# A change to a kernel

A Trainium2 kernel in raw Bass. Each change is traced through the code before it is run; then its result is given, and at the end why.

## The inputs

From the reference program:

~~~python
D_MODEL = 1024
BATCH = 1
SEQ = 1024
DEPTH = 1
DEC_BATCH = 8
DEC_SEQ = 1
PAST_LEN = 1024
PAGE_SIZE = 128
DA_HEADS = 4
DA_QK_DIM = 64
DA_V_DIM = 2 * DA_QK_DIM
FX_HEADS = 8
FX_DIM = 64
DA_Q_COLS = DA_HEADS * 2 * DA_QK_DIM
DA_K_COLS = DA_HEADS * 2 * DA_QK_DIM
DA_V_COLS = DA_HEADS * DA_V_DIM
FX_COLS = FX_HEADS * FX_DIM
D_IN = DA_Q_COLS + DA_K_COLS + DA_V_COLS + 3 * FX_COLS + FX_HEADS
MIX_WIDTH = DA_HEADS * DA_V_DIM + FX_HEADS * FX_DIM
D_FF = 2816
CONV_W = 3
ROPE_THETA = 10000.0
Q_BLOCK = 128
NORM_EPS = 1e-6
kernel_name = "hymba_diff_fox_convffn_step"
_drawn_inputs = setup_inputs
def setup_inputs(seed: int = 0) -> dict:
    key = jax.random.key(seed)
    ks = iter(jax.random.split(key, 40))
    f32 = jnp.float32
    nrm = lambda shape, s=1.0: jax.random.normal(next(ks), shape, f32) * s
    n_pages = PAST_LEN // PAGE_SIZE
    n_pool = (DEC_BATCH * n_pages * 5) // 4
    perm = jax.random.permutation(next(ks), n_pool)[:DEC_BATCH * n_pages]
    page_table = perm.reshape(DEC_BATCH, n_pages).astype(jnp.int32)
    return {
        "x_prompt": nrm((BATCH, SEQ, D_MODEL)),
        "x_sample": nrm((DEC_BATCH, DEC_SEQ, D_MODEL)),
        "cache_diff_k": nrm((DEPTH, n_pool, PAGE_SIZE, DA_HEADS, 2 * DA_QK_DIM)),
        "cache_diff_v": nrm((DEPTH, n_pool, PAGE_SIZE, DA_HEADS, DA_V_DIM)),
        "cache_fox_k": nrm((DEPTH, n_pool, PAGE_SIZE, FX_HEADS, FX_DIM)),
        "cache_fox_v": nrm((DEPTH, n_pool, PAGE_SIZE, FX_HEADS, FX_DIM)),
        "cache_fox_logf": jax.nn.log_sigmoid(3.0 + nrm((DEPTH, n_pool, PAGE_SIZE, FX_HEADS))),
        "state_ffn_conv": nrm((DEPTH, DEC_BATCH, CONV_W - 1, D_FF)),
        "page_table": page_table,
        "attn_pre_g": 1.0 + nrm((DEPTH, D_MODEL), 0.02),
        "w_in": nrm((DEPTH, D_MODEL, D_IN), D_MODEL ** -0.5),
        "b_f": 3.0 + nrm((DEPTH, FX_HEADS), 0.1),
        "lam_q1": nrm((DEPTH, DA_QK_DIM), 0.1),
        "lam_k1": nrm((DEPTH, DA_QK_DIM), 0.1),
        "lam_q2": nrm((DEPTH, DA_QK_DIM), 0.1),
        "lam_k2": nrm((DEPTH, DA_QK_DIM), 0.1),
        "subln_g": 1.0 + nrm((DEPTH, DA_V_DIM), 0.02),
        "w_o": nrm((DEPTH, MIX_WIDTH, D_MODEL), MIX_WIDTH ** -0.5),
        "attn_post_g": 1.0 + nrm((DEPTH, D_MODEL), 0.02),
        "ffn_pre_g": 1.0 + nrm((DEPTH, D_MODEL), 0.02),
        "w_gate": nrm((DEPTH, D_MODEL, D_FF), D_MODEL ** -0.5),
        "w_up": nrm((DEPTH, D_MODEL, D_FF), D_MODEL ** -0.5),
        "conv_w": nrm((DEPTH, CONV_W, D_FF), CONV_W ** -0.5),
        "conv_b": nrm((DEPTH, D_FF), 0.02),
        "w_down": nrm((DEPTH, D_FF, D_MODEL), D_FF ** -0.5),
        "ffn_post_g": 1.0 + nrm((DEPTH, D_MODEL), 0.02),
    }
def setup_inputs(seed=0):
    import zlib
    import numpy as np
    out = dict(_drawn_inputs(seed))
    spreads = {}
    factors = {'lam_q2': 8.0,
     'subln_g': 3.59,
     'attn_post_g': 3.51,
     'ffn_pre_g': 2.781,
     'conv_b': 5.025,
     'ffn_post_g': 16.997,
     'cache_fox_logf': 2.99}
    for name, (base, spread) in spreads.items():
        noise = np.random.default_rng([zlib.crc32(name.encode()), seed]).standard_normal(out[name].shape)
        drawn = base * np.exp(spread * noise) if base else spread * noise
        out[name] = __import__('jax').numpy.asarray(drawn.astype(out[name].dtype))
    for name, factor in factors.items():
        out[name] = (out[name] * factor).astype(out[name].dtype)
    return out
~~~

## The kernel

This version passes the check below. Parts that the changes do not touch are left out, as marked.

~~~python
import math
from contextlib import ExitStack
import numpy as np
import concourse.bass as bass
from concourse import mybir
F32 = mybir.dt.float32
F32R = mybir.dt.float32r
BF16 = mybir.dt.bfloat16
I32 = mybir.dt.int32
ALU = mybir.AluOpType
ACT = mybir.ActivationFunctionType
AX = mybir.AxisListType.X
P = 128
D = 1024
KC = D // P
SEQ = 1024
NT = SEQ // P
DB = 8
TOK = SEQ + DB
THIRD = TOK // 3
PAGES = 8
PAST = PAGES * P
NPOOL = DB * PAGES * 5 // 4
MAPS = 8
HD = 64
GRP = MAPS * HD
# ... lines 27 to 30 left out
SCALE = HD ** -0.5
NEG = -1e37
THETA = 10000.0
LO_ROW = 32
QA, KA, QF, KF, VA, VF = range(6)
# ... lines 36 to 38 left out
C_ID, C_MASK, C_SUFFIX, C_ONES, C_HM, C_SELB, C_SIGN, C_ROPE, C_SELH = (
    0, 128, 256, 384, 512, 1024, 1032, 1040, 1040 + 9 * P)
C_END = C_SELH + MAPS * P
def shape_constants():
# ... lines 43 to 51 left out
    c[:, C_HM:C_HM + GRP] = np.where(diff[:, None], (col[None, :] // P) == (m[:, None] // 2),
                                     (col[None, :] // HD) == m[:, None])
    c[:, C_SIGN] = ~diff | (m % 2 == 0)
    c[:, C_SIGN + 1] = diff & (m % 2 == 1)
    c[:, C_SELB:C_SELB + DB] = (i[:, None] % HD // MAPS) == np.arange(DB)[None, :]
    half = HD // 2
    inv = np.float32(THETA) ** (-np.arange(half, dtype=np.float32) / np.float32(half))
    for t in range(NT + 1):
        pos = (t * P + i if t < NT else np.full(P, PAST)).astype(np.float32)
        ang = (pos[:, None] * inv[None, :]).astype(np.float32).astype(np.float64)
        at = C_ROPE + t * P
        c[:, at:at + half] = c[:, at + half:at + HD] = np.cos(ang)
# ... lines 64 to 71 stand in the diff
        self.nc, self.base, self.n, self.made = nc, base, 0, {}
    def at(self, off, name, cols, dt=F32):
        assert off + (2 if dt == BF16 else 4) * cols <= 212800, (name, off + 4 * cols)
        key = (off, name, cols, dt)
        if key not in self.made:
            self.made[key] = self._make(off, name, cols, dt)
        return self.made[key]
    def _make(self, off, name, cols, dt):
        self.n += 1
        return self.nc.alloc_sbuf_tensor_at(f"{name}_{self.n}", [P, cols], dt, offset=self.base + off)
def view(tensor, **dims):
    names = list(dims)
    return tensor[:, :].rearrange("p (%s) -> p %s" % (" ".join(names), " ".join(names)),
                             **{n: dims[n] for n in names[:-1]})
HT_BYTES = 4 * KC * TOK
R_HI, R_LO = 0, HT_BYTES
R_ID = 2 * HT_BYTES + 512
R_SMALL = R_ID + 512
R_F = R_SMALL + 256
R_PT = R_F + 864
# ... lines 92 to 98 stand in the diff
R_ROPE = R_ZS - 4 * (KC * P + (NT + 1) * P)
R_TMP = R_ROPE - 8 * GRP
def project(nc, io, place):
    ht_hi = view(place.at(R_HI, "ht_hi", KC * TOK, F32R), k=KC, t=TOK)
    ht_lo = view(place.at(R_LO, "ht_lo", KC * TOK, F32R), k=KC, t=TOK)
    ht_hi_f = ht_hi.bitcast(F32)
    ident = place.at(R_ID, "ident", P)
# ... lines 106 to 124 left out
    scores = place.at(o, "scores", DB * PAGES * 16); o += 4 * DB * PAGES * 16
# ... lines 126 to 133 left out
    sem = lambda n: io["ctx"].enter_context(nc.semaphore("a_" + n))
    consts_in, ssq_done, ms_done, rstd_done = map(sem, ["consts_in", "ssq_done", "ms_done", "rstd_done"])
    x_in = [sem(f"x_in{s}") for s in range(XS)]
    xn_done, tr_done, hi_done, lo_done = map(sem, ["xn_done", "tr_done", "hi_done", "lo_done"])
    raw_in = [sem(f"raw_in{s}") for s in range(RAW)]
    w_hi_done, w_lo_done, proj_done, evac, rope_step = map(sem, ["w_hi_done", "w_lo_done", "proj_done", "evac", "rope_step"])
    z_done, z_copy = map(sem, ["z_done", "z_copy"])
# ... lines 141 to 151 left out
    PS = io["PS"]
# ... lines 153 to 156 left out
    NS = NT + 1
    steps = [(i, t) for i in range(6) for t in range(NS)]
# ... lines 159 to 170 left out
    with nc.Block() as block:
        @block.sync
        def _(sp):
            def load_x(t):
# ... lines 175 to 177 left out
                src = io["x"][t * P:t * P + P, :] if t < NT else io["xs"]
# ... lines 179 to 345 left out
        def _(dve):
# ... lines 347 to 385 left out
            for j, (i, t) in enumerate(steps):
# ... lines 387 to 390 left out
                if uses_zraw(i, t):
# ... lines 392 to 395 left out
                    if t == NT:
                        ins = dve.tensor_tensor(zs[0:DB, blk, :], PS[0:DB, j % 4, :], src, ALU.add)
# ... lines 398 to 404 left out
                    if is_rope(i, t):
# ... lines 406 to 422 left out
                        last = dve.tensor_tensor(dst, tmp[0:n, 0, :], tmp[0:n, 1, :], ALU.add)
# ... lines 424 to 444 left out
        def _(pe):
# ... lines 446 to 488 left out
def value_pages(io, place):
# ... lines 490 to 495 left out
    def load(sp, g):
        page = sp.value_load(io["pt_sb"][0:1, g:g + 1], min_val=0, max_val=NPOOL - 1)
        for kind, cache in enumerate((io["c_dv"], io["c_fv"])):
            sp.dma_start(slot(g)[:, kind * GRP:(kind + 1) * GRP], cache[bass.ds(page * P, P), :]).then_inc(vp_in[g % VP][0], 16)
    return slot, vp_in, load
def decode_constants(io, place):
    consts = place.at(R_ROPE, "consts", C_ROPE - C_SUFFIX)
    lamv = view(place.at(R_TMP, "lam_vectors", 6 * HD), v=6, n=HD)
    if "d_consts_in" not in io:
        io["d_consts_in"] = io["ctx"].enter_context(io["nc"].semaphore("d_consts_in"))
    def load(sp):
        sp.dma_start(consts[:, :], io["consts"][:, C_SUFFIX:C_ROPE]).then_inc(io["d_consts_in"], 16)
        for n, name in enumerate(("lam_q1", "lam_k1", "lam_q2", "lam_k2")):
            sp.dma_start(lamv[:, n, :], io[name].to_broadcast([P, HD])).then_inc(io["d_consts_in"], 16)
    return consts, lamv, io["d_consts_in"], load
def attention_inputs(io, place):
# ... lines 512 to 527 stand in the diff
        k, v = (io["o_dk"], io["o_dv"]) if u < 4 else (io["o_fk"], io["o_fv"])
# ... lines 529 to 535 stand in the diff
    scores = place.at(R_SCORES, "scores", 2 * DB * PAGES * MAPS)
    sc5 = scores[:, :].rearrange("p (k b n m) -> p k b n m", k=2, b=DB, m=MAPS)
    sck = scores[:, :].rearrange("p (k c) -> p k c", k=2)
    f_sb = place.at(R_F, "f_tmp", 3 * (NT + 1) * MAPS)
    lf = view(place.at(R_LF, "lf_pages", DB * PAGES * MAPS), b=DB, n=PAGES * MAPS)
# ... lines 541 to 543 left out
    epad = view(place.at(o, "e_pad", 2 * DB * PAGES * HD), k=2, g=DB * PAGES, c=HD); o += 8 * DB * PAGES * HD
    consts, lamv, consts_in, _ = decode_constants(io, place)
    suffix, ones = consts[:, 0:P], consts[:, P:2 * P]
    hm = consts[:, C_HM - C_SUFFIX:C_HM - C_SUFFIX + GRP]
# ... lines 548 to 556 left out
    cols = place.at(o, "cols", 16); o += 64
# ... lines 558 to 560 left out
    PS = io["PS"]
    DOUT, FB, MT, MC, NM, LC, OD, OF = (PS[:, n, :] for n in (0, 1, 2, 3, 4, 5, 6, 7))
    mx, mxc, l_r, coef, lam = (cols[:, n:n + 1] for n in range(5))
    lsum = cols[:, 6:8]
    sem = lambda n: io["ctx"].enter_context(nc.semaphore("d_" + n))
    zeroed, v_step, fb_done, mt_done, nm_done, e_done, lc_done = map(
        sem, ["zeroed", "v_step", "fb_done", "mt_done", "nm_done", "e_done", "lc_done"])
    pads_ready, padded, sel_done, lam_step = map(sem, ["pads_ready", "padded", "sel_done", "lam_step"])
    v_used = sem("v_used")
    diag8 = ident[0:DB, 0:DB].rearrange("p (k b m) -> p k b m", k=1, m=1).to_broadcast([DB, 2, DB, MAPS])
    with nc.Block() as block:
        @block.sync
        def _(sp):
# ... lines 574 to 577 left out
            load_constants, load_unit = attention_inputs(io, place)[-2:]
# ... lines 579 to 585 left out
        def _(pool):
            pool.memset(epad[:, :, :, :], 0.0).then_inc(zeroed, 1)
        @block.scalar
        def _(act):
# ... lines 590 to 600 left out
        def _(dve):
            count = [0]
            def step(ins):
                ins.then_inc(v_step, 1)
                count[0] += 1
                dve.wait_ge(v_step, count[0])
# ... lines 607 to 640 left out
            for k in range(2):
                nb = negm[:, :].rearrange("p (k b n m) -> p k b n m", k=2, b=DB, n=1)[:, k].to_broadcast([P, DB, PAGES, MAPS])
# ... lines 643 to 667 left out
        def _(pe):
            pe.wait_ge(consts_in, 80)
# ... lines 670 to 675 left out
            pe.matmul(FB.rearrange("p (b n m) -> p b n m", b=DB, m=MAPS), ones[0:DB, :],
                      lfpad[0:DB, :].rearrange("p (b n m) -> p b n m", b=DB, n=1).to_broadcast([DB, DB, PAGES, MAPS]),
                      start=False, stop=True, skip_group_check=True).then_inc(fb_done, 1)
            pe.wait_ge(v_step, io["D_M1"])
            pe.transpose(MT[:, 0:P], m1[:, :], ident[:, :]).then_inc(mt_done, 1)
            pe.matmul(MC[:, 0:1], npad[0:DB, :], ones[0:DB, 0:1], start=True, stop=True).then_inc(mt_done, 1)
            pe.wait_ge(v_step, io["D_DIAG"])
            pe.matmul(NM[:, 0:P], ones, diag[:, :], start=True, stop=True).then_inc(nm_done, 1)
            pe.wait_ge(v_step, io["D_L"])
            pe.matmul(LC[:, 0:1], m1[:, :], ones[:, 0:1], start=True, stop=False)
            pe.matmul(LC[:, 0:1], npad[0:DB, :], ones[0:DB, 0:1], start=False, stop=True).then_inc(lc_done, 1)
            pe.wait_ge(padded, 2 * DB)
            for k, g in enumerate((VA, VF)):
                pe.matmul(DOUT[k * HD:(k + 1) * HD, :], npad[0:DB, k * HD:(k + 1) * HD], zs[0:DB, g, :], start=True, stop=False,
                          skip_group_check=True)
# ... lines 691 to 698 left out
            for k, dst in ((0, OD), (1, OF)):
                ins = pe.matmul(dst[0:DB, :], selb[k * HD:(k + 1) * HD, :], gated[k * HD:(k + 1) * HD, :], start=True, stop=True)
# ... lines 701 to 703 left out
    return [view(place.at(at, name, KC * D, dt), k=KC, n=D) for name, at, dt in parts]
def attend(nc, io, place):
    ident = place.at(R_ID, "ident", P)
    small = place.at(R_SMALL, "small", 64)
# ... lines 708 to 784 stand in the diff
                    sp.wait_ge(t_done, p_end[UNITS - 1])
                sp.dma_start(wo_raw[:, 4 * s:4 * s + 4, :], io["w_o"].rearrange("(k p) n -> p k n", p=P)[:, 4 * s:4 * s + 4, :]).then_inc(wo_in, 16)
            sp.wait_ge(wo_in, 32)
        @block.gpsimd
# ... lines 789 to 881 stand in the diff
                dve.wait_ge(s, steps[n])
            dve.wait_ge(lft_done, 1)
# ... lines 884 to 1047 stand in the diff
    for k in range(KC):
        for n, (w, a) in enumerate(((w_hi, ht_hi), (w_hi, ht_lo), (w_lo, ht_hi))):
            ins = pe.matmul(PS[:, bank, 0:THIRD], w[:, slot, k, :], a[:, k, i * THIRD:(i + 1) * THIRD],
                            start=(k == 0 and n == 0), stop=(k == KC - 1 and n == 2))
    return ins
def ffn_weights(io, place):
# ... lines 1054 to 1064 left out
    def split_hi(act, q):
        act.wait_ge(raw_in[q % 2], 16 * (q // 2 + 1))
        act.activation(w_hi[:, q % WR, :, :], raw[:, q % 2, :, :], ACT.Copy).then_inc(gu_hi, 1)
    def split_lo(pool, q):
        pool.wait_ge(gu_hi, q + 1)
        pool.tensor_tensor(w_lo[:, q % WR, :, :], raw[:, q % 2, :, :], w_hi[:, q % WR, :, :].bitcast(F32), ALU.subtract).then_inc(gu_lo, 1)
    return w_hi, w_lo, gu_lo, load, split_hi, split_lo
def merge(nc, io, place):
    ident = place.at(R_ID, "ident", P)
# ... lines 1074 to 1078 left out
    o_all = view(place.at(o, "o_all", NT * D), t=NT, n=D); o += 4 * NT * D
# ... lines 1080 to 1087 left out
    st = view(place.at(o, "stat", 32 * 4), k=4, c=32); o += 512
    assert o <= 212800, o
    PS = io["PS"]
    sem = lambda n: io["ctx"].enter_context(nc.semaphore("c_" + n))
    sub_in, consts_in, consts_done, zeroed, w_hi_done, w_lo_done = map(sem, ["sub_in", "consts_in", "consts_done", "zeroed", "w_hi_done", "w_lo_done"])
    x_in = [sem("x_in0"), sem("x_in1")]
    x2_stored = [sem("x2_stored0"), sem("x2_stored1")]
    a_sq, a_rstd, a_norm, pool_step, t_done, t_hi, t_lo, b_done = map(
# ... lines 1096 to 1098 left out
    NS = NT + 1
    rows = lambda t: P if t < NT else DB
    attn = lambda t: o_all[:, t, :] if t < NT else osamp[0:DB, :]
    y_of = lambda t: PS[0:rows(t), 2 * (t % 2):2 * (t % 2) + 2, :].rearrange("p b c -> p (b c)")
    a_batch, h_batch, nb = {}, {}, 0
# ... lines 1104 to 1111 left out
    A, Y, X = 0, 16, 20
    with nc.Block() as block:
        @block.sync
        def _(sp):
# ... lines 1116 to 1118 left out
            for t in range(NS + 1):
# ... lines 1120 to 1123 left out
                if t < NS:
                    if t >= 2:
                        sp.wait_ge(x2_done, t - 1)
                    src = io["x"][t * P:(t + 1) * P, :] if t < NT else io["xs"]
# ... lines 1128 to 1311 left out
def ffn(nc, io, place):
    ident = place.at(R_ID, "ident", P)
# ... lines 1314 to 1319 left out
    a_hi = view(place.at(o, "act_hi", 4 * TOK, F32R), s=4, t=TOK); o += 16 * TOK
    a_lo = view(place.at(o, "act_lo", 4 * TOK, F32R), s=4, t=TOK); o += 16 * TOK
# ... lines 1322 to 1330 left out
    stat = view(place.at(o, "stat", 4 * 16), k=4, c=16); o += 256
# ... lines 1332 to 1334 left out
    bias = cst[:, :, 2 * DB + 3]
# ... lines 1336 to 1343 left out
    PS = io["PS"]
    sem = lambda n: io["ctx"].enter_context(nc.semaphore("e_" + n))
# ... lines 1346 to 1356 left out
    t_done, y_sq, y_step, y_rstd, n_done, out_early, out_late = map(
        sem, ["t_done", "y_sq", "y_step", "y_rstd", "n_done", "out_early", "out_late"])
    NG = FC // 2
    NS = NT + 1
    PER = 3 * KC
    rows = lambda t: P if t < NT else DB
# ... lines 1363 to 1547 left out
            def unit(q):
                f, up = divmod(q, 2)
                s = q % WR
                pe.wait_ge(gu_lo, q + 1)
                for i in range(3):
                    if f:
                        pe.wait_ge((g_evac, mul_done)[up], 3 * (f - 1) + i + 1)
                    if q == 0 and i < 2:
                        continue
                    ins = ffn_product(pe, PS, (GATE_BANKS, UP_BANKS)[up][i], w_hi, w_lo, ht_hi, ht_lo, s, i)
                ins.then_inc((gate_done, up_done)[up], 1)
# ... lines 1559 to 1633 left out
def build(nc, io):
    with ExitStack() as ctx:
        io["ctx"], io["nc"] = ctx, nc
        place = Place(nc, 16544)
        io["PS"] = ctx.enter_context(nc.psum_tensor("PS", [P, 8, 512], F32))
        io["pt_sb"] = nc.alloc_sbuf_tensor_at("pt_sb", [1, DB * PAGES], I32, offset=place.base + R_PT)
        io["q_dram"] = nc.dram_tensor("q_dram", (SEQ, 2 * GRP), F32).ap()
        io["qs_dram"] = nc.dram_tensor("qs_dram", (DB, 2 * GRP), F32).ap()
        io["x2_dram"] = nc.dram_tensor("x2_dram", (TOK, D), F32).ap()
        io.update(D_PADS=6, D_M1=12, D_DIAG=15, D_SUB=18, D_PN=20, D_L=24, D_GATED=28)
# ... lines 1644 to 1650 left out
    arrays, io = {}, {}
# ... lines 1652 to 1654 left out
        io[name] = nc.dram_tensor(f"in_{name}", a.shape, mybir.dt.from_np(a.dtype), kind="ExternalInput").ap()
    consts = shape_constants()
    arrays["in_consts"] = consts
    io["consts"] = nc.dram_tensor("in_consts", consts.shape, F32, kind="ExternalInput").ap()
    for short, name in _ALIAS.items():
        io[short] = io[name]
    for name, _ in _OUTS:
        io[name] = nc.dram_tensor(f"out_{name}", _FLAT[name], F32, kind="ExternalOutput").ap()
# ... lines 1663 to 1665 left out
~~~

## The check

Each version is built for the chip and then run in the instruction-level simulator with its race detector on. The run must end, and the outputs must be finite and agree with the reference within bounds. A version can fail by a data race, a semaphore race, a deadlock, NaN or inf, wrong values, a read of memory that it has not written, or a refusal by the build. The simulator fills memory that was never written with NaN and refuses most reads of bytes that still belong to an earlier tile.

## Change 1, to the kernel above

~~~diff
--- before.py
+++ after.py
@@ -64,8 +64,8 @@
         c[:, at + HD:at + HD + half] = -np.sin(ang)
         c[:, at + HD + half:at + 2 * HD] = np.sin(ang)
     for h in range(MAPS):
-        c[h, C_SELH + h * P:C_SELH + (h + 1) * P] = 1.0
-        c[LO_ROW + h, C_SELH + h * P:C_SELH + (h + 1) * P] = 1.0
+        for row in (0, LO_ROW, HD, HD + LO_ROW):
+            c[row + h, C_SELH + h * P:C_SELH + (h + 1) * P] = 1.0
     return c
 class Place:
     def __init__(self, nc, base):
@@ -92,7 +92,6 @@
 R_OS = R_SMALL + 1408
 R_FREE = R_OS + 4 * D
 R_LF = R_OS + 1024
-R_OT = 4 * (12 * SEQ + 4 * SEQ)
 R_WO = R_FREE + 4 * NT * D
 R_ZS = R_FREE + 4 * (4 * KC * GRP + 6 * GRP + 6 * GRP + (NT + 1) * P + KC * P)
 R_SCORES = R_ZS + 4 * (6 * GRP + 8 * GRP)
@@ -512,16 +511,19 @@
     o = R_WO
     qk = view(place.at(o, "qk_rows", 2 * 2 * NT * P), s=2, a=2, t=NT, n=P); o += 16 * NT * P
     o += 16 * NT * P
-    vr = view(place.at(o, "v_raw", 2 * NT * P), s=2, t=NT, n=P); o += 8 * NT * P
-    probs = view(place.at(o, "probs", 4 * SEQ), s=4, n=SEQ); o += 16 * SEQ
-    asum = view(place.at(o, "a_sum", 2 * SEQ), s=2, n=SEQ); o += 8 * SEQ
+    vr = view(place.at(o, "v_rows", 2 * NT * P), s=2, t=NT, n=P); o += 8 * NT * P
+    probs = view(place.at(o, "probs", 6 * SEQ), s=6, n=SEQ); o += 24 * SEQ
     assert o <= R_ZS
-    craw, selraw = asum[:, 0, 0:2 * P], probs[:, 3, :]
+    craw = probs[:, 2, 0:4 * P].rearrange("p (a h n) -> p a h n", a=2, h=2)
+    selraw = probs[:, 3, :]
     if "b_load_in" not in io:
         io["b_load_in"] = [io["ctx"].enter_context(io["nc"].semaphore(f"b_{n}")) for n in ("load_in0", "load_in1", "consts_in")]
     *load_in, consts_in = io["b_load_in"]
     def load_constants(sp):
-        sp.dma_start(craw, io["consts"][:, C_ID:C_ID + 2 * P]).then_inc(consts_in, 16)
+        src = io["consts"][:, C_ID:C_ID + 2 * P].rearrange("(h p) (a n) -> p a h n", h=2, a=2)
+        for m in range(2):
+            for h in range(2):
+                sp.dma_start(craw[m * HD:(m + 1) * HD, :, h, :], src[:, :, h, :]).then_inc(consts_in, 16)
         sp.dma_start(selraw, io["consts"][:, C_SELH:C_SELH + MAPS * P]).then_inc(consts_in, 16)
     def load_unit(sp, u, parts=(0, 1, 2)):
         q, c, kc = io["q_dram"], u * P, u % 4 * P
@@ -529,7 +531,7 @@
         k_q_v = ((qk[:, u % 2, 0, :, :], k, kc), (qk[:, u % 2, 1, :, :], q, c), (vr[:, u % 2, :, :], v, kc))
         for dst, src, at in [k_q_v[n] for n in parts]:
             sp.dma_start(dst, src[:, at:at + P].rearrange("(t p) c -> p t c", p=P)).then_inc(load_in[u % 2], 16)
-    return qk, vr, probs, asum, craw, selraw, load_in, consts_in, load_constants, load_unit
+    return qk, vr, probs, craw, selraw, load_in, consts_in, load_constants, load_unit
 def decode(nc, io, place):
     ident = place.at(R_ID, "ident", P)
     zs = view(place.at(R_ZS, "z_sample", 6 * GRP), g=6, n=GRP)
@@ -708,77 +710,73 @@
     neg_lam = small[:, 50:51]
     f_sb = place.at(R_F, "f_tmp", 3 * (NT + 1) * MAPS)
     o = 0
-    ks = view(place.at(o, "k_split", 4 * SEQ, F32R), s=2, m=2, n=SEQ); o += 16 * SEQ
-    qh = view(place.at(o, "q_hi", 4 * SEQ, F32R), s=2, m=2, n=SEQ); o += 16 * SEQ
-    ql = view(place.at(o, "q_lo", 4 * SEQ, F32R), s=2, m=2, n=SEQ); o += 16 * SEQ
-    vh = view(place.at(o, "v_hi", 2 * NT * P, F32R), s=2, t=NT, n=P); o += 8 * NT * P
-    vl = view(place.at(o, "v_lo", 2 * NT * P, F32R), s=2, t=NT, n=P); o += 8 * NT * P
+    kt = view(place.at(o, "k_t", 2 * SEQ), s=2, n=SEQ); o += 8 * SEQ
+    qt = view(place.at(o, "q_t", 2 * SEQ), s=2, n=SEQ); o += 8 * SEQ
+    at = view(place.at(o, "a_t", 3 * 2 * SEQ), s=3, m=2, k=NT, q=P); o += 24 * SEQ
+    asum = view(place.at(o, "a_sum", 2 * SEQ), s=2, n=SEQ); o += 8 * SEQ
+    ot = view(place.at(o, "o_transposed", 2 * P), s=2, q=P); o += 8 * P
     assert o <= R_ID
     o = R_FREE
     o_all = view(place.at(o, "o_all", NT * D), t=NT, n=D); o += 4 * NT * D
     assert o == R_WO
-    qk_rows, vr, probs, asum, craw, selraw, load_in, consts_in, _, load_unit = attention_inputs(io, place)
+    qk_rows, vr, probs, craw, selraw, load_in, consts_in, _, load_unit = attention_inputs(io, place)
     o += 40 * NT * P + 24 * SEQ
     wo_raw = output_weights(place)[0]
-    ath = view(place.at(o, "a_hi", 4 * SEQ, F32R), s=2, k=NT, q=2 * P); o += 16 * SEQ
-    atl = view(place.at(o, "a_lo", 4 * SEQ, F32R), s=2, k=NT, q=2 * P); o += 16 * SEQ
-    ot = view(place.at(R_OT, "o_transposed", 2 * P), q=2, n=P)
+    o = R_ZS + 4 * 6 * GRP
     cb = place.at(o, "gate_sums", SEQ, F32R); o += 4 * SEQ
     selh = view(place.at(o, "sel_head", MAPS * P, F32R), h=MAPS, n=P); o += 4 * MAPS * P
-    cmask = place.at(o, "mask_bf", P, BF16); o += 2 * P
-    cid = place.at(o, "ident_bf", P, BF16); o += 2 * P
+    cid = view(place.at(o, "ident_bf", 4 * P, BF16), a=2, h=2, n=P); o += 8 * P
     stat = view(place.at(o, "stat", 8 * 8), s=8, c=8); o += 256
     assert o <= 212800
-    lft, csum, ones = probs[0:MAPS, 0, :], probs[0:MAPS, 1, :], probs[0:MAPS, 2, :]
+    lft, csum, ones = probs[0:MAPS, 0, :], probs[0:MAPS, 1, :], probs[0:MAPS, 5, :]
     PS = io["PS"]
     sem = lambda n: io["ctx"].enter_context(nc.semaphore("b_" + n))
     consts_done, ones_done, lft_done, cb_step = map(sem, ["consts_done", "ones_done", "lft_done", "cb_step"])
-    t_done, t_hi, t_lo, v_hi_done, v_ready = map(sem, ["t_done", "t_hi", "t_lo", "v_hi_done", "v_ready"])
-    zero_done, pv_copy, ot_done = map(sem, ["zero_done", "pv_copy", "ot_done"])
-    wo_in = sem("wo_in")
-    NPREP = 4
-    qk_done, max_step, max_done, exp_done, a_step, a_ready, pv_done, o_done = map(
-        sem, ["qk_done", "max_step", "max_done", "exp_done", "a_step", "a_ready", "pv_done", "o_done"])
+    t_done, act_evac, dve_evac, wo_in = map(sem, ["t_done", "act_evac", "dve_evac", "wo_in"])
+    qk_done = [sem("qk_done0"), sem("qk_done1")]
+    max_done, exp_done, l_step, a_ready, pv_done, pv_copy, back_done, o_done = map(
+        sem, ["max_done", "exp_done", "l_step", "a_ready", "pv_done", "pv_copy", "back_done", "o_done"])
     UNITS = 8
-    jobs = [(u, 2 * g + t, maps) for u in range(UNITS) for g in range(NT // 2)
-            for maps in ([(0, 1)] if u < 4 else [(0,), (1,)]) for t in range(2)]
-    NJ = len(jobs)
-    first_job = [8 * u if u < 4 else 32 + 16 * (u - 4) for u in range(UNITS + 1)]
-    maps_before = [0]
-    for _, _, maps in jobs:
-        maps_before.append(maps_before[-1] + len(maps))
-    probs_slot = lambda J, k: 2 * (J % 2) + k if jobs[J][0] < 4 else J % 4
+    NJ = UNITS * NT
+    unit = lambda J: J // NT
+    tile = lambda J: J % NT
+    fox = lambda J: J >= 4 * NT
+    PREP = (("k", 0), ("k", 1), ("q", 0), ("q", 1))
     blocks_of = lambda t: [(c, min(4, t + 1 - c)) for c in range(0, t + 1, 4)]
     def prep_at(J):
-        u = jobs[J][0]
-        n = J - first_job[u]
-        every = (first_job[u + 1] - first_job[u]) // NPREP
-        return None if u + 1 == UNITS or n % every else n // every
-    t_end, p_end, nb = [0] * NJ, [NPREP] + [0] * (UNITS - 1), NPREP
+        u, n = unit(J) + 1, tile(J) - 4
+        return (u,) + PREP[n] if n >= 0 and u < UNITS else None
+    turns = [(None, u, kind, half) for u, (kind, half) in ((0, p) for p in PREP)]
     for J in range(NJ + 2):
-        if J < NJ and prep_at(J) is not None:
-            nb += 1
-            p_end[jobs[J][0] + 1] = nb
+        if J < NJ and prep_at(J):
+            turns.append((None,) + prep_at(J))
         if J >= 2:
-            nb += len(blocks_of(jobs[J - 2][1]))
-            t_end[J - 2] = nb
-    s_bank, s_free = [], []
-    at, last_in = 0, [0] * 4
-    for J, (_, t, maps) in enumerate(jobs):
-        for _ in maps:
-            w = t // 4 + 1
-            s_bank.append(at)
-            s_free.append(max(last_in[at:at + w]))
-            last_in[at:at + w] = [len(s_bank)] * w
-            at = (at + w) % 4
-    def s_psum(M, n):
-        return PS[:, s_bank[M]:s_bank[M] + -(-n // 512), :].rearrange("p b c -> p (b c)")[:, 0:n]
+            turns += [(J - 2, m, c, nblk) for m in range(1 + fox(J - 2)) for c, nblk in blocks_of(tile(J - 2))]
+    on_act = [(b[2] == "q") if b[0] is None else b[1] == 0 for b in turns]
+    act_count, dve_count = [0], [0]
+    for x in on_act:
+        act_count.append(act_count[-1] + x)
+        dve_count.append(dve_count[-1] + (not x))
+    t_end = [1 + max(n for n, b in enumerate(turns) if b[0] == J) for J in range(NJ)]
+    p_end = [1 + max(n for n, b in enumerate(turns) if b[0] is None and b[1] == u) for u in range(UNITS)]
+    s_bank, s_free, at_bank, last_in = [], [], 0, [0] * 4
+    for J in range(NJ):
+        w = 2 * (tile(J) // 4 + 1)
+        s_bank.append(at_bank)
+        s_free.append(max(last_in[at_bank:at_bank + w]))
+        last_in[at_bank:at_bank + w] = [J + 1] * w
+        at_bank = (at_bank + w) % 4
+    def s_psum(J, m):
+        n = (tile(J) + 1) * P
+        w = tile(J) // 4 + 1
+        first = s_bank[J] + m * w
+        return PS[:, first:first + w, :].rearrange("p b c -> p (b c)")[:, 0:n]
     with nc.Block() as block:
         @block.sync
         def _(sp):
             for u in range(2, UNITS):
                 sp.wait_ge(t_done, p_end[u - 2])
-                sp.wait_ge(v_ready, u - 1)
+                sp.wait_ge(pv_done, NT * (u - 1))
                 load_unit(sp, u)
             for s in (1, 0):
                 if s == 0:
@@ -789,93 +787,56 @@
         def _(pool):
             pool.memset(cb[:, :].bitcast(F32), 0.0).then_inc(ones_done, 1)
             pool.memset(ones, 1.0).then_inc(ones_done, 1)
-            for G in range(NJ // 2):
-                u, t, _ = jobs[2 * G]
-                if G >= 2:
-                    pool.wait_ge(pv_done, G - 1)
-                for x in (ath, atl):
-                    pool.memset(x[:, G % 2, t + 1, 0:P].bitcast(F32), 0.0).then_inc(zero_done, 1)
-                n = 2 * G - first_job[u]
-                if G and n != (4 if u < 4 else 6):
-                    continue
-                u = u + 1 if G else 0
-                if u == UNITS:
-                    continue
-                pool.wait_ge(v_hi_done, u + 1)
-                pool.tensor_tensor(vl[:, u % 2, :, :], vr[:, u % 2, :, :], vh[:, u % 2, :, :].bitcast(F32), ALU.subtract).then_inc(v_ready, 1)
+        def evacuate(eng, copy, done, n):
+            J = turns[n][0]
+            eng.wait_ge(t_done, n + 1)
+            if J is None:
+                _, u, kind, half = turns[n]
+                if u >= 2:
+                    for m in range(2):
+                        eng.wait_ge(qk_done[m], NT * (u - 1))
+                copy((kt, qt)[kind == "q"][:, u % 2, half * 512:half * 512 + 512], PS[:, 4 + n % 3, :]).then_inc(done, 1)
+            else:
+                _, m, c, nblk = turns[n]
+                if J >= 3:
+                    eng.wait_ge(pv_done, J - 2)
+                copy(at[:, J % 3, m, c:c + nblk, :], PS[:, 4 + n % 3, 0:nblk * P].rearrange("p (k q) -> p k q", q=P)).then_inc(done, 1)
         @block.scalar
         def _(act):
             b = 0
-            act.wait_ge(consts_in, 32)
-            act.activation(cid[:, :], craw[:, 0:P], ACT.Copy).then_inc(consts_done, 1)
-            act.activation(cmask[:, :], craw[:, P:2 * P], ACT.Copy).then_inc(consts_done, 1)
+            act.wait_ge(consts_in, 80)
+            act.activation(cid[:, :, :, :], craw, ACT.Copy).then_inc(consts_done, 1)
             act.activation(selh[:, :, :], selraw.rearrange("p (h n) -> p h n", n=P), ACT.Copy).then_inc(consts_done, 1)
-            def prep_hi(n, u):
+            def turned(to):
                 nonlocal b
-                act.wait_ge(t_done, b + 1)
-                if n == 0 and u >= 2:
-                    act.wait_ge(qk_done, maps_before[first_job[u - 1]])
-                kind, half = divmod(n, 2)
-                cols = slice(half * 512, (half + 1) * 512)
-                for m in range(2):
-                    src = PS[m * HD:(m + 1) * HD, 4 + b % 3, :]
-                    if kind == 0:
-                        ins = act.activation(ks[0:HD, u % 2, m, cols], src, ACT.Copy)
-                    else:
-                        act.activation(qh[0:HD, u % 2, m, cols], src, ACT.Copy)
-                        ins = act.activation(qh[HD:, u % 2, m, cols], src, ACT.Copy)
-                ins.then_inc(t_hi, 1)
-                b += 1
-            def v_hi(u):
-                act.wait_ge(load_in[u % 2], 16 * 3 * (u // 2 + 1))
-                if u >= 2:
-                    act.wait_ge(pv_done, first_job[u - 1] // 2)
-                act.activation(vh[:, u % 2, :, :], vr[:, u % 2, :, :], ACT.Copy).then_inc(v_hi_done, 1)
-            def evac(G):
-                w = P if jobs[2 * G][0] < 4 else HD
-                act.wait_ge(pv_done, G + 1)
-                if G:
-                    act.wait_ge(ot_done, G)
-                act.activation(ot[0:w, :, :].rearrange("p q n -> p (q n)"), PS[0:w, 7, 0:2 * P], ACT.Copy).then_inc(pv_copy, 1)
-            for n in range(NPREP):
-                prep_hi(n, 0)
-            v_hi(0)
-            for J in range(NJ + 3):
-                if J < NJ and prep_at(J) is not None:
-                    prep_hi(prep_at(J), jobs[J][0] + 1)
+                while b < to:
+                    if on_act[b]:
+                        kind = turns[b][2]
+                        evacuate(act, lambda dst, src: act.activation(dst, src, ACT.Copy, scale=SCALE if kind == "q" else 1.0), act_evac, b)
+                    b += 1
+            turned(len(PREP))
+            for J in range(NJ + 4):
+                if J < NJ:
+                    for m in range(2):
+                        act.wait_ge(max_done, 2 * J + m + 1)
+                        if J >= 3 and not fox(J - 3):
+                            act.wait_ge(a_ready, J - 2)
+                        elif J >= 3:
+                            act.wait_ge(t_done, t_end[J - 3])
+                        act.activation(probs[:, 2 * (J % 3) + m, 0:(tile(J) + 1) * P], s_psum(J, m),
+                                       ACT.Exp, bias=stat[:, J % 8, m:m + 1], accum_out=stat[:, J % 8, 2 + m:3 + m]).then_inc(exp_done, 1)
                 if 2 <= J < NJ + 2:
-                    G, half = divmod(J - 2, 2)
-                    for c, nblk in blocks_of(jobs[J - 2][1]):
-                        act.wait_ge(t_done, b + 1)
-                        if G >= 2:
-                            act.wait_ge(pv_done, G - 1)
-                        act.activation(ath[:, G % 2, c:c + nblk, half * P:(half + 1) * P],
-                                       PS[:, 4 + b % 3, 0:nblk * P].rearrange("p (k q) -> p k q", q=P), ACT.Copy).then_inc(t_hi, 1)
-                        b += 1
-                if J < NJ:
-                    u, t, maps = jobs[J]
-                    for m in maps:
-                        M = maps_before[J] + (m if u < 4 else 0)
-                        n = (t + 1) * P
-                        act.wait_ge(max_done, M + 1)
-                        if u < 4 and J >= 2:
-                            act.wait_ge(a_ready, J - 1)
-                        elif u >= 4:
-                            act.wait_ge(a_ready, first_job[4])
-                            if J >= first_job[4] + 4:
-                                act.wait_ge(t_done, t_end[J - 4])
-                        k = m if u < 4 else 0
-                        act.activation(probs[:, probs_slot(J, k), 0:n], s_psum(M, n),
-                                       ACT.Exp, bias=stat[:, J % 8, k:k + 1], scale=SCALE,
-                                       accum_out=stat[:, J % 8, 2 + k:3 + k]).then_inc(exp_done, 1)
-                    if J - first_job[u] == 4 and u + 1 < UNITS:
-                        v_hi(u + 1)
-                if J >= 4 and J % 2 == 0:
-                    evac((J - 4) // 2)
+                    turned(t_end[J - 2])
+                if 3 <= J < NJ + 3 and fox(J - 3):
+                    K = J - 3
+                    act.wait_ge(pv_done, K + 1)
+                    if K >= 4 * NT + 2:
+                        act.wait_ge(back_done, K - 4 * NT - 1)
+                    act.activation(ot[:, K % 2, :], PS[:, 7, K % 2 * P:(K % 2 + 1) * P], ACT.Copy).then_inc(pv_copy, 1)
         @block.vector
         def _(dve):
             b = 0
-            steps = [0, 0, 0]
+            steps = [0, 0]
             def step(n, s, ins):
                 ins.then_inc(s, 1)
                 steps[n] += 1
@@ -884,164 +845,169 @@
             step(0, cb_step, dve.tensor_copy(lft, PS[0:MAPS, 0:2, :].rearrange("p b c -> p (b c)")))
             dve.wait_ge(ones_done, 2)
             step(0, cb_step, dve.tensor_tensor_scan(csum, ones, lft, 0.0, ALU.mult, ALU.add))
-            step(0, cb_step, dve.tensor_scalar(csum, csum, -1.0 / SCALE, None, ALU.mult))
-            step(0, cb_step, dve.tensor_copy(cb[0:MAPS, :], csum))
-            step(0, cb_step, dve.tensor_tensor(cb[LO_ROW:LO_ROW + MAPS, :], csum, cb[0:MAPS, :].bitcast(F32), ALU.subtract))
-            def prep_lo(n, u):
+            step(0, cb_step, dve.tensor_scalar(csum, csum, -1.0, None, ALU.mult))
+            for m in range(2):
+                hi = cb[m * HD:m * HD + MAPS, :]
+                step(0, cb_step, dve.tensor_copy(hi, csum))
+            for m in range(2):
+                lo = cb[m * HD + LO_ROW:m * HD + LO_ROW + MAPS, :]
+                step(0, cb_step, dve.tensor_tensor(lo, csum, cb[0:MAPS, :].bitcast(F32), ALU.subtract))
+            def turned(to):
                 nonlocal b
-                kind, half = divmod(n, 2)
-                dve.wait_ge(t_hi, b + 1)
-                cols = slice(half * 512, (half + 1) * 512)
+                while b < to:
+                    if not on_act[b]:
+                        evacuate(dve, dve.tensor_copy, dve_evac, b)
+                    b += 1
+            def maxima(J):
                 for m in range(2):
-                    src = PS[m * HD:(m + 1) * HD, 4 + b % 3, :]
-                    dst, high = ((ks[HD:, u % 2, m, cols], ks[0:HD, u % 2, m, cols]), (ql[0:HD, u % 2, m, cols], qh[0:HD, u % 2, m, cols]))[kind]
-                    ins = dve.tensor_tensor(dst, src, high.bitcast(F32), ALU.subtract)
-                ins.then_inc(t_lo, 1)
-                b += 1
-            for n in range(NPREP):
-                prep_lo(n, 0)
-            def rows_out(G):
-                u, t, maps = jobs[2 * G]
-                w = P if u < 4 else HD
-                c = u * P + (0 if u < 4 else maps[0] * HD)
-                dve.wait_ge(ot_done, G + 1)
-                for half in range(2):
-                    dve.tensor_scalar(o_all[:, t + half, c:c + w], PS[:, 7, (2 + half) * P:(2 + half) * P + w],
-                                      stat[:, (2 * G + half) % 8, 4:5], None, ALU.mult).then_inc(o_done, 1)
+                    dve.wait_ge(qk_done[m], J + 1)
+                    if J >= 4:
+                        dve.wait_ge(exp_done, 2 * (J - 3))
+                    dve.tensor_reduce(stat[:, J % 8, m:m + 1], s_psum(J, m), AX, ALU.max, negate=True).then_inc(max_done, 1)
+            def weights(J):
+                st = stat[:, J % 8, :]
+                n = (tile(J) + 1) * P
+                dve.wait_ge(exp_done, 2 * J + 2)
+                if fox(J):
+                    dve.reciprocal(st[:, 4:6], st[:, 2:4]).then_inc(l_step, 1)
+                    steps[1] += 1
+                    return
+                step(1, l_step, dve.reciprocal(st[:, 4:6], st[:, 2:4]))
+                step(1, l_step, dve.scalar_tensor_tensor(st[:, 6:7], st[:, 2:3], neg_lam, st[:, 5:6], ALU.mult, ALU.mult))
+                if J >= 2:
+                    dve.wait_ge(t_done, t_end[J - 2])
+                p0 = 2 * (J % 3)
+                dve.scalar_tensor_tensor(asum[:, J % 2, 0:n], probs[:, p0 + 1, 0:n], st[:, 6:7], probs[:, p0, 0:n],
+                                         ALU.mult, ALU.add).then_inc(a_ready, 1)
+            def rows_out(J):
+                u, t = unit(J), tile(J)
+                src = PS[:, 7, (2 + J % 2) * P:(3 + J % 2) * P]
+                dst, l_r = o_all[:, t, u * P:(u + 1) * P], stat[:, J % 8, 4:6]
+                if fox(J):
+                    dve.wait_ge(back_done, J - 4 * NT + 1)
+                    dve.wait_ge(l_step, l_count[J])
+                    dve.tensor_tensor(dst.rearrange("p (m c) -> p m c", m=2), src.rearrange("p (m c) -> p m c", m=2),
+                                      l_r.rearrange("p (m c) -> p m c", c=1).to_broadcast([P, 2, HD]), ALU.mult).then_inc(o_done, 1)
+                else:
+                    dve.wait_ge(pv_done, J + 1)
+                    dve.tensor_scalar(dst, src, l_r[:, 0:1], None, ALU.mult).then_inc(o_done, 1)
+            l_count = [2 * J + 2 if not fox(J) else 8 * NT + J - 4 * NT + 1 for J in range(NJ)]
+            turned(len(PREP))
             for J in range(NJ + 4):
+                late = J < NJ and tile(J) >= 4
+                if late:
+                    weights(J - 1)
                 if J < NJ:
-                    u, t, maps = jobs[J]
-                    n = (t + 1) * P
-                    for m in maps:
-                        M = maps_before[J] + (m if u < 4 else 0)
-                        k = m if u < 4 else 0
-                        dve.wait_ge(qk_done, M + 1)
-                        if J >= 4:
-                            dve.wait_ge(exp_done, maps_before[J - 3])
-                        step(2, max_step, dve.tensor_reduce(stat[:, J % 8, 6 + k:7 + k], s_psum(M, n), AX, ALU.max))
-                        dve.tensor_scalar(stat[:, J % 8, k:k + 1], stat[:, J % 8, 6 + k:7 + k], -SCALE, None, ALU.mult).then_inc(max_done, 1)
-                if J >= 5 and J % 2:
-                    rows_out((J - 5) // 2)
-                if 1 <= J <= NJ and jobs[J - 1][0] < 4:
-                    st = stat[:, (J - 1) % 8, :]
-                    n = (jobs[J - 1][1] + 1) * P
-                    dve.wait_ge(exp_done, maps_before[J])
-                    step(1, a_step, dve.reciprocal(st[:, 4:6], st[:, 2:4]))
-                    step(1, a_step, dve.scalar_tensor_tensor(st[:, 6:7], st[:, 2:3], neg_lam, st[:, 5:6], ALU.mult, ALU.mult))
-                    if J >= 3:
-                        dve.wait_ge(t_done, t_end[J - 3])
-                    p0 = 2 * ((J - 1) % 2)
-                    dve.scalar_tensor_tensor(asum[:, (J - 1) % 2, 0:n], probs[:, p0 + 1, 0:n], st[:, 6:7], probs[:, p0, 0:n],
-                                             ALU.mult, ALU.add).then_inc(a_ready, 1)
-                if J < NJ:
-                    n = prep_at(J)
-                    if n is not None:
-                        prep_lo(n, u + 1)
+                    maxima(J)
+                if 1 <= J <= NJ and not late:
+                    weights(J - 1)
+                if J >= 4:
+                    rows_out(J - 4)
                 if 2 <= J < NJ + 2:
-                    for c, nblk in blocks_of(jobs[J - 2][1]):
-                        dve.wait_ge(t_hi, b + 1)
-                        G, half = divmod(J - 2, 2)
-                        sl = (slice(None), G % 2, slice(c, c + nblk), slice(half * P, (half + 1) * P))
-                        dve.tensor_tensor(atl[sl], PS[:, 4 + b % 3, 0:nblk * P].rearrange("p (k q) -> p k q", q=P), ath[sl].bitcast(F32),
-                                          ALU.subtract).then_inc(t_lo, 1)
-                        b += 1
-                if 1 <= J <= NJ and jobs[J - 1][0] >= 4:
-                    dve.wait_ge(exp_done, maps_before[J])
-                    dve.reciprocal(stat[:, (J - 1) % 8, 4:5], stat[:, (J - 1) % 8, 2:3]).then_inc(a_ready, 1)
+                    turned(t_end[J - 2])
         @block.tensor
         def _(pe):
             b = 0
             for t in range(NT):
                 ins = pe.transpose(PS[0:MAPS, t // 4, t % 4 * P:t % 4 * P + P], f_sb[:, t * MAPS:(t + 1) * MAPS], ident[:, :])
             ins.then_inc(lft_done, 1)
-            pe.wait_ge(consts_done, 3)
+            pe.wait_ge(consts_done, 2)
             def bank():
                 if b >= 3:
-                    pe.wait_ge(t_lo, b - 2)
+                    if on_act[b - 3]:
+                        pe.wait_ge(act_evac, act_count[b - 2])
+                    else:
+                        pe.wait_ge(dve_evac, dve_count[b - 2])
                 return PS[:, 4 + b % 3, :]
-            def prep(n, u):
+            def prep(u, kind, half):
                 nonlocal b
-                kind, half = divmod(n, 2)
-                if n == 0:
+                if (kind, half) == PREP[0]:
                     pe.wait_ge(load_in[u % 2], 16 * 3 * (u // 2 + 1))
                 dst = bank()
                 for c in range(4):
-                    ins = pe.transpose(dst[:, c * P:(c + 1) * P], qk_rows[:, u % 2, kind, 4 * half + c, :], ident[:, :])
+                    ins = pe.transpose(dst[:, c * P:(c + 1) * P], qk_rows[:, u % 2, (kind == "q") + 0, 4 * half + c, :], ident[:, :])
                 ins.then_inc(t_done, 1)
                 b += 1
-            def qk(J):
-                u, t, maps = jobs[J]
-                s = u % 2
-                if J == first_job[u]:
-                    pe.wait_ge(t_lo, p_end[u])
-                for m in maps:
-                    M = maps_before[J] + (m if u < 4 else 0)
-                    if s_free[M]:
-                        pe.wait_ge(exp_done, s_free[M])
-                    elif M == 0:
-                        pe.wait_ge(cb_step, 5)
-                    rows = slice(t * P, (t + 1) * P)
-                    for half in range(t // 4 + 1):
-                        n = min(512, (t + 1) * P - half * 512)
-                        w = max(n, 2 * P)
-                        keys = slice(half * 512, half * 512 + w)
-                        dst = PS[:, s_bank[M] + half, :]
-                        pe.matmul(dst[:, 0:w], qh[:, s, m, rows], ks[:, s, m, keys], start=True, stop=False, skip_group_check=True)
-                        if half == t // 4:
-                            pe.matmul(dst[:, n - P:n], cid[:, :], cmask[:, :], start=False, stop=False, skip_group_check=True)
-                        if u >= 4:
-                            pe.matmul(dst[:, 0:w], selh[:, 2 * (u - 4) + m, :], cb[:, keys], start=False, stop=False, skip_group_check=True)
-                        ins = pe.matmul(dst[:, 0:w], ql[0:HD, s, m, rows], ks[0:HD, s, m, keys], start=False, stop=True, skip_group_check=True)
-                    ins.then_inc(qk_done, 1)
+            def scores(J):
+                u, t = unit(J), tile(J)
+                if t == 0:
+                    pe.wait_ge(act_evac, act_count[p_end[u]])
+                    pe.wait_ge(dve_evac, dve_count[p_end[u]])
+                if s_free[J]:
+                    pe.wait_ge(exp_done, 2 * s_free[J])
+                elif J == 0:
+                    pe.wait_ge(cb_step, 7)
+                halves = range(t // 4 + 1)
+                width = lambda h: min(512, (t + 1) * P - h * 512)
+                last = width(halves[-1])
+                half_rows = [slice(0, HD), slice(HD, P)]
+                for h in halves:
+                    for m, r in enumerate(half_rows):
+                        pe.matmul(s_psum(J, m)[:, h * 512:h * 512 + width(h)], qt[r, u % 2, t * P:(t + 1) * P],
+                                  kt[r, u % 2, h * 512:h * 512 + width(h)], start=True, stop=False, skip_group_check=True)
+                if fox(J):
+                    for h in halves:
+                        for m, r in enumerate(half_rows):
+                            pe.matmul(s_psum(J, m)[:, h * 512:h * 512 + width(h)], selh[r, 2 * (u - 4) + m, :],
+                                      cb[r, h * 512:h * 512 + width(h)], start=False, stop=False, skip_group_check=True)
+                for h in range(2):
+                    for m, r in enumerate(half_rows):
+                        ins = pe.matmul(s_psum(J, m)[:, t * P:(t + 1) * P], cid[r, 0, h, :], cid[r, 1, h, :],
+                                        start=False, stop=h == 1, skip_group_check=True)
+                        if h:
+                            ins.then_inc(qk_done[m], 1)
             def turn(J):
                 nonlocal b
-                u, t, maps = jobs[J]
-                if u < 4:
+                t = tile(J)
+                if fox(J):
+                    pe.wait_ge(exp_done, 2 * J + 2)
+                else:
                     pe.wait_ge(a_ready, J + 1)
+                for m in range(1 + fox(J)):
+                    src = probs[:, 2 * (J % 3) + m, :] if fox(J) else asum[:, J % 2, :]
+                    for c, nblk in blocks_of(t):
+                        dst = bank()
+                        for k in range(nblk):
+                            ins = pe.transpose(dst[:, k * P:(k + 1) * P], src[:, (c + k) * P:(c + k + 1) * P], ident[:, :])
+                        ins.then_inc(t_done, 1)
+                        b += 1
+            def pv(J):
+                u, t = unit(J), tile(J)
+                pe.wait_ge(act_evac, act_count[t_end[J]])
+                pe.wait_ge(dve_evac, dve_count[t_end[J]])
+                if fox(J):
+                    if J >= 4 * NT + 2:
+                        pe.wait_ge(pv_copy, J - 4 * NT - 1)
+                    for k in range(t + 1):
+                        for m in range(2):
+                            c = slice(m * HD, (m + 1) * HD)
+                            ins = pe.matmul(PS[c, 7, J % 2 * P:(J % 2 + 1) * P], vr[:, u % 2, k, c], at[:, J % 3, m, k, :],
+                                            start=k == 0, stop=k == t, skip_group_check=True)
                 else:
-                    pe.wait_ge(exp_done, maps_before[J + 1])
-                src = asum[:, J % 2, :] if u < 4 else probs[:, probs_slot(J, 0), :]
-                for c, nblk in blocks_of(t):
-                    dst = bank()
-                    for k in range(nblk):
-                        ins = pe.transpose(dst[:, k * P:(k + 1) * P], src[:, (c + k) * P:(c + k + 1) * P], ident[:, :])
-                    ins.then_inc(t_done, 1)
-                    b += 1
-            def pv(G):
-                u, t, maps = jobs[2 * G]
-                pe.wait_ge(t_lo, t_end[2 * G + 1])
-                pe.wait_ge(zero_done, 2 * G + 2)
-                if 2 * G == first_job[u]:
-                    pe.wait_ge(v_ready, u + 1)
-                if G:
-                    pe.wait_ge(o_done, 2 * G)
-                w = P if u < 4 else HD
-                c = 0 if u < 4 else maps[0] * HD
-                for k in range(t + 2):
-                    for n, (v, x) in enumerate(((vh, ath), (vh, atl), (vl, ath))):
-                        ins = pe.matmul(PS[0:w, 7, 0:2 * P], v[:, u % 2, k, c:c + w], x[:, G % 2, k, :],
-                                        start=(k == 0 and n == 0), stop=(k == t + 1 and n == 2))
+                    if J >= 2:
+                        pe.wait_ge(o_done, J - 1)
+                    for k in range(t + 1):
+                        ins = pe.matmul(PS[:, 7, (2 + J % 2) * P:(3 + J % 2) * P], at[:, J % 3, 0, k, :], vr[:, u % 2, k, :],
+                                        start=k == 0, stop=k == t)
                 ins.then_inc(pv_done, 1)
-            def turn_back(G):
-                w = P if jobs[2 * G][0] < 4 else HD
-                pe.wait_ge(pv_copy, G + 1)
-                for half in range(2):
-                    ins = pe.transpose(PS[:, 7, (2 + half) * P:(2 + half) * P + w], ot[0:w, half, :], ident[0:w, 0:w])
-                ins.then_inc(ot_done, 1)
-            for n in range(NPREP):
-                prep(n, 0)
+            def turn_back(J):
+                K = J - 4 * NT
+                pe.wait_ge(pv_copy, K + 1)
+                pe.wait_ge(o_done, J - 1)
+                pe.transpose(PS[:, 7, (2 + J % 2) * P:(3 + J % 2) * P], ot[:, J % 2, :], ident[:, :]).then_inc(back_done, 1)
+            for p in PREP:
+                prep(0, *p)
             for J in range(NJ + 4):
                 if J < NJ:
-                    qk(J)
-                    n = prep_at(J)
-                    if n is not None:
-                        prep(n, jobs[J][0] + 1)
+                    scores(J)
+                    if prep_at(J):
+                        prep(*prep_at(J))
+                if 3 <= J < NJ + 3:
+                    pv(J - 3)
                 if 2 <= J < NJ + 2:
                     turn(J - 2)
-                if J >= 5 and J % 2:
-                    turn_back((J - 5) // 2)
-                if J >= 4 and J % 2 == 0 and J - 4 < NJ:
-                    pv((J - 4) // 2)
+                if J >= 4 and fox(J - 4):
+                    turn_back(J - 4)
 WR = 3
 GATE_BANKS, UP_BANKS = (2, 3, 4), (0, 1, 5)
 def ffn_product(pe, PS, bank, w_hi, w_lo, ht_hi, ht_lo, slot, i):
~~~

### Trace

**Step 1. Hunks.**
- `shape_constants`: selector rows at 0, 32, 64, 96.
- `R_OT` removed.
- `attention_inputs`: `probs` has six slots, `asum` leaves it, `craw` moves to slot 2 and is loaded by four DMAs.
- `attend` buffers: `kt`, `qt`, `at`, `asum`, `ot` low; `cb`, `selh`, `cid`, `stat` after `R_ZS`. New schedule lists and bank table.
- SP waits on `pv_done`. The Pool keeps two memsets.
- ACT and DVE share transpose evacuations; ACT does Exp and the fox `ot` copy.
- DVE: seven `cb_step` steps, negated maxima, `l_step`, `rows_out`.
- PE: 64-row score products, F32 `pv`, fox `turn_back`. Bank 7 is double-buffered by columns.

**Step 2. Space.** Low region: 8192+8192+24576+8192+1024 = 50176, below `R_ID` = 66560. `R_WO` = 105344. Inputs take 16384+16384+8192+24576 = 65536, ending at 170880, and `R_ZS` = 171392, so the assert holds. From 171392+12288 = 183680: 4096+4096+1024+256 gives 193152. `wo_raw` spans 105344..138112, covering `qk_rows` and the gap; its s=0 half waits `p_end[7]`. It fits.

**Step 3. Constants.** `src` splits 128 rows into h and p, so `craw[m*64+p, a, h, n]` holds row h*64+p of the identity or mask. Each `sp.dma_start` has 64×2×128 on both sides. Increments: 4+1 DMAs, 80, matching `act.wait_ge(consts_in, 80)`. Summing both h products of `cid[r, 0, h, :]` with `cid[r, 1, h, :]` rebuilds the mask. `consts_done` reaches 2, as awaited.
Does `craw` at 154496 disturb decode? It used to lie at 162688, on decode's `consts`, and `selraw` on `lam_vectors`. The waits before the prefetch and the buffer at 154496 are left out, so this stays open.

**Step 4. Gate sums.** The Pool zeroes all of `cb`; DVE waits `ones_done` 2. Steps: copy, scan, scale, two hi, two lo = 7; PE waits 7. Outputs start at 0, 64, 32, 96; both inputs of the subtraction start at 0, so the two-quadrant hazard of the Trainium skill's VectorE page does not arise. Factor -1.0 fits because q is now scaled on evacuation and Exp has no scale. `selh` rows 64+h and 96+h serve the second half. Slots 0, 1 and 5 are consumed before `cb_step` 7, hence before any Exp. Slots 2 and 3 are read only by ACT, and `consts_done` to PE, `qk_done` to DVE and `max_done` back to ACT put its J=1 Exp behind those reads.

**Step 5. Score banks.** Tiles 0..3 use pairs (0,1),(2,3),(0,1),(2,3); tiles 4..7 use all four, m=0 in 0,1 and m=1 in 2,3. `at_bank` never overruns. Can two row tiles write one bank together? The 0..63 and 64..127 products go to different banks in one job. Bank 2 changes from m=0 at t=3 to m=1 at t=4, but `exp_done >= 2*s_free` stands between. Each bank gets one start over all the columns used, then accumulates. Stop covers only the diagonal columns; the Trainium skill's PSUM page says `last_mm` has no observable effect, and the check is skipped.

**Step 6. Reuse.** Exp(J) overwrites `probs` slot J%3: J=3 waits `a_ready` 1, weights(0). J=35 waits `t_end[32]`. `asum` waits `t_end[J-2]`. `at` J=3 waits `pv_done` 1. `kt`/`qt` for u=2 wait both `qk_done` at 8. `vr` for u=2 waits `pv_done` 8. `stat` slot J%8: weights and rows_out of J-8 precede maxima(J) on DVE, and Exp waits `max_done`. `l_step` is 64 after diff jobs; fox J=32 expects 65, one increment each. All match.

**Step 7. Cycles.** PE at J: scores, prep, pv(J-3), turn(J-2), turn_back(J-4). DVE runs `rows_out(J-4)` before `turned(t_end[J-2])`, yet fox rows_out waits for a turn_back behind PE's turn. Can turn(J-2) need a DVE evacuation of the same trip? Four blocks are A,A,D,D: block 3 reuses block 0's bank, on ACT. Trips with tile(J)=6,7 prepend a q prep, also ACT: A,A,A,D,D, so blocks 3 and 4 need ACT only. Trips with k preps (D) have tile(J-2)=2,3, three blocks, with no reuse. ACT evacuates before its `ot` copy. Diff `weights(J-1)` waits turn(J-3), one trip earlier. At the tail, J=67: turn_back(63) waits `pv_copy` 32 from ACT trip 66 and `o_done` 62 from trip 65. No cycle.

**Step 8. Values.** Diff `pv`: `at` [keys,q] transposed times `vr` [keys,v] gives [q,v], scaled by 1/l0; `asum` carries p0 + p1·neg_lam·l0/l1. Fox `pv` gives [v,q] per 64 partitions, then is transposed and scaled per half. Maths agrees. Operands are F32 on both sides; `cb`/`selh` are both F32R and `cid` BF16 on both sides.

**Step 9. Bank 7.** Diff `pv(J)` writes column block 2+J%2 after `o_done` J-1, i.e. rows_out(J-2). Can rows_out(J-1), reading block 2+(J-1)%2 of the same bank on DVE, overlap? It waits only `pv_done` J; besides that `o_done` J-1, PE pv(J) waits only evacuations. Nothing orders them. In fox jobs ACT's copy reads blocks 0,1 while DVE reads 2,3 and PE writes. The bytes are disjoint: pv(34) waits copy(32), turn_back(32) waits rows_out(30), turn_back(33) rows_out(31), ot(34) waits `back_done` 1. By bytes it is ordered; by bank × quadrant it is not, and the Trainium skill's PSUM page says such overlap raises a collision on the chip. The start flags clear only bits, and each bank-7 group closes before another opens on its quadrants, so values survive. Whether the detector judges by byte or by bank is not printed.

**Step 10. Weighing.** Counts, space, reuse and the trip order close. The riskiest access is PE's write of bank 7 beside a DVE or ACT read; by bytes, `pe.wait_ge(o_done, J - 1)` and the `pv_copy` wait close it. If the detector works by bank it would be the first failure, a data race. The hidden prefetch waits are a smaller risk. The forecast is a pass with real doubt on bank 7.

Verdict before the run: it passes the check (chance of passing: 62 in 100).

### Result

The version failed with a data race.

~~~text
PsumBankConflict: PSUM bank conflict (core 0): DVE READ(PS) and the earlier PE WRITE(PS) both use PSUM bank 7, partitions 0-31, and nothing orders them: the earlier instruction is PE instruction #1613 and engine DVE is only synchronized with PE instructions through #1607.
Prior Instruction I-7427 :  PE Matmult out=[dt.float32@PS_set+3968:[[4096, 128], [1, 128]]] in=[dt.float32@v_rows_54_5075_set+128:[[2048, 128], [1, 128]], dt.float32@a_t_58_5431_set+2176:[[6144, 128], [1, 128]]] start_tensor_calc=False stop_tensor_calc=True tile_size=(128, 128) tile_position=(0, 0)  update:S[b_pv_done]++1
Current Instruction I-6372 : DVE TensorScalarPtr wait:S[b_pv_done]>=1 out=[dt.float32@o_all_61_5434_set:[[8192, 128], [1, 128]]] in=[dt.float32@PS_set+3840:[[4096, 128], [1, 128]], dt.float32@stat_68_5441_set+4:[[64, 128], [1, 1]]] op0=AluOpType.mult reverse0=False op1=AluOpType.bypass reverse1=False apply_transpose=False is_tensor_scalar_addr=False is_scalar_tensor_tensor=False is_tensor_tensor_scan=False negate_second_output=False  update:S[b_o_done]++1
~~~

## Trying a fix

Step 9. `PS+3968` is block 3, last product of `pv(1)`; `PS+3840` is block 2, read by `rows_out(0)` after only `b_pv_done` 1. Bank 7 needs every `pv`, `ot` copy, `turn_back` and `rows_out` in one chain, the fox jobs' unordered pairs included.

~~~diff
--- before.py
+++ after.py
@@ -974,4 +974,6 @@
             def pv(J):
                 u, t = unit(J), tile(J)
+                if J:
+                    pe.wait_ge(o_done, J)
                 pe.wait_ge(act_evac, act_count[t_end[J]])
                 pe.wait_ge(dve_evac, dve_count[t_end[J]])
@@ -985,6 +987,4 @@
                                             start=k == 0, stop=k == t, skip_group_check=True)
                 else:
-                    if J >= 2:
-                        pe.wait_ge(o_done, J - 1)
                     for k in range(t + 1):
                         ins = pe.matmul(PS[:, 7, (2 + J % 2) * P:(3 + J % 2) * P], at[:, J % 3, 0, k, :], vr[:, u % 2, k, :],
@@ -1003,10 +1003,10 @@
                     if prep_at(J):
                         prep(*prep_at(J))
+                if J >= 4 and fox(J - 4):
+                    turn_back(J - 4)
                 if 3 <= J < NJ + 3:
                     pv(J - 3)
                 if 2 <= J < NJ + 2:
                     turn(J - 2)
-                if J >= 4 and fox(J - 4):
-                    turn_back(J - 4)
 WR = 3
 GATE_BANKS, UP_BANKS = (2, 3, 4), (0, 1, 5)
~~~

Bank 7 becomes a chain: `turn_back(J-1)`, `rows_out(J-1)`, `pv(J)`, the `ot` copy of J. In one trip `rows_out` needs only that trip's scores and the `turn_back`, both now ahead of `pv` on PE, so no cycle appears. Counts and space do not change. The score and transpose banks keep one engine at a time. What remains is a second fault behind the first, in values or in left-out waits. Chance of passing: 84 in 100.

The patched version passed the check.

The run confirms that the race is gone and that the check shows no second fault; the patched version was not run on a chip. It cures the fault: `pv(J)` waits for `rows_out(J-1)`, and the earlier `turn_back` keeps the fox chain acyclic. The run did not test the hunks singly. Given up is, in the diff jobs, the overlap of `pv(J)` with `rows_out(J-1)`, and in the fox jobs that with the `ot` copy of J-1, for which bank 7's column blocks were alternated.

## Why change 1 failed

The rule, from the Trainium skill's PSUM page, goes by bank × quadrant: an overlap of two engines there raises `PSUM_COLLISION` and mostly corrupts the reader, disjoint columns included. Before the change, `pe.wait_ge(o_done, 2 * G)` held each `pv(G)` until the previous pair's reads had ended. On a chip the result would be at risk whenever the two overlap in time.

The trace in hindsight. Step 9 found the exact pair: "PE pv(J) waits only evacuations. Nothing orders them." Step 10 kept a doubt about it but forecast a pass on the order by bytes: "by bytes, `pe.wait_ge(o_done, J - 1)` and the `pv_copy` wait close it." It left open whether the detector judges by bytes. The check does not say how the detector judges PSUM, but the rule cited in step 9 is by bank × quadrant and not by address, so an unordered pair in one bank should have weighed against the change. Trying J=1 would have shown that even the quoted wait is absent there.

The passing kernel also packed bank 7, but its chain was serial: within a pair, `pv_copy` and `ot_done` ordered the copy, the transposes and the reads. The change cut that chain, and step 9 never compared the two. The patched version restores it job by job.

The space sums in step 2 and the trip order in step 7 recount correctly. The trace named no other definite fault.

To carry over. When a change double-buffers a PSUM result by columns within one bank, check that waits order every two accesses of that bank and quadrant by different engines, across neighbouring jobs as well, and reads against reads included. Disjoint columns close nothing.
